# A change to a kernel

A Trainium2 kernel in raw Bass. Each change is traced through the code before it is run; then its result is given, and at the end why.

## The inputs

From the reference program:

~~~python
D_MODEL = 1024
BATCH = 1
SEQ = 256
DEPTH = 2
N_MIXERS = 2
SB_HEADS = 16
SB_HEAD_DIM = D_MODEL // SB_HEADS
SB_BLOCK = 128
RET_HEADS = 4
RET_QK_DIM = D_MODEL // RET_HEADS
RET_V_DIM = 2 * D_MODEL // RET_HEADS
RET_CHUNK = 128
ROPE_BASE = 10000.0
MLP_HIDDEN = 4 * D_MODEL
RMS_EPS = 1e-6
GN_EPS = 1e-6
N_SB_LAYERS = (DEPTH + N_MIXERS - 1) // N_MIXERS
N_RET_LAYERS = DEPTH // N_MIXERS
F32 = jnp.float32
N_A_LAYERS = DEPTH // 2
N_B_LAYERS = DEPTH - N_A_LAYERS
EPS = 1e-6
NEG_INF = -1e30
ROPE_THETA = 10000.0
GLA_HEADS = 4
GLA_DK = D_MODEL // (2 * GLA_HEADS)
GLA_DV = D_MODEL // GLA_HEADS
GLA_GATE_RANK = 16
GLA_TAU = 16.0
GLA_CHUNK = 64
GLA_IN = 2 * GLA_HEADS * GLA_DK + 2 * GLA_HEADS * GLA_DV + GLA_GATE_RANK
NSA_HEADS = 16
NSA_KV_HEADS = 4
NSA_GROUP = NSA_HEADS // NSA_KV_HEADS
NSA_HEAD_DIM = D_MODEL // NSA_HEADS
CMP_BLOCK = 32
CMP_STRIDE = 16
CMP_HIDDEN = 4 * NSA_HEAD_DIM
SEL_BLOCK = 64
SEL_TOPK = 16
WINDOW = 512
NSA_QCHUNK = 32
FFN_DIM = 2816
def setup_inputs(seed=0):
    out = dict(first_inputs(seed))
    for name, value in second_inputs(seed + 1).items():
        if name != "x":
            out[name + "_2"] = value
    return out
def setup_inputs(seed=0):
    import zlib
    import numpy as np
    out = dict(_drawn_inputs(seed))
    spreads = {}
    factors = {'norm_ffn_2': 3.129,
     'gla_norm_2': 4.837,
     'kv_norm_2': 8.0,
     'cmp_pe_k_2': 64.0,
     'cmp_pe_v_2': 64.0,
     'ffn_conv_b_2': 3.095,
     'norm_final_2': 8.678}
    for name, (base, spread) in spreads.items():
        noise = np.random.default_rng([zlib.crc32(name.encode()), seed]).standard_normal(out[name].shape)
        drawn = base * np.exp(spread * noise) if base else spread * noise
        out[name] = __import__('jax').numpy.asarray(drawn.astype(out[name].dtype))
    for name, factor in factors.items():
        out[name] = (out[name] * factor).astype(out[name].dtype)
    return out
~~~

## The kernel

This version passes the check below. Parts that the changes do not touch are left out, as marked.

~~~python
import numpy as np
import concourse.bass as bass
from concourse import mybir
F32 = mybir.dt.float32
F32R = mybir.dt.float32r
I32 = mybir.dt.int32
ALU = mybir.AluOpType
ACT = mybir.ActivationFunctionType
AX = mybir.AxisListType
T = 256
D = 1024
P = 128
TT = T // P
KT = D // P
PIECE = 2048
RING = 3
EPS = 1e-6
NEG = -1e30
SB_HEADS, RET_HEADS, GLA_HEADS, NSA_HEADS, NSA_KV = 16, 4, 4, 16, 4
MLP_C = 4 * D // 512
FFN_TILES = 2816 // P
FFN_C = FFN_TILES // 2
CMP = 16
SOFT_CAP = 30.0
GAINS = 9
S_GAIN = 0
S_CONV = S_GAIN + GAINS * KT
S_BALPHA = S_CONV + 2 * FFN_TILES * 8
S_W2K = S_BALPHA + 4
S_W2V = S_W2K + 2 * P
S_PE = S_W2V + 2 * 64
S_ALPHA = S_PE + 2 * 16
S_ID = S_ALPHA + 512
S_TOTAL = S_ID + P
N_LOW = KT * 16
N_GATE = KT * 48
N_TOTAL = N_LOW + N_GATE + 80
TAB = 1100
C_NTRI, C_NONE = 0, P
C_COS, C_SIN = 0, T
C_LEVEL = 0
C_RCOS, C_RSIN, C_SWAP, C_CAUSAL = 0, T, 2 * T, 2 * T + P
C_CADD = C_CAUSAL + 384
C_CMUL = C_CADD + TT * CMP
C_BD = C_CMUL + TT * CMP
DECAY = RET_HEADS * 384
G_SB = 0
G_MLP = (16, 80)
G_RET = 48
G_GLA = 112
G_FFN = (128, 179)
G_NSA = 161
G_END = 212
ARENA = 17408
def build(nc, ws, small, narrow, tables, decay, rows, x_in, out):
    from contextlib import ExitStack
    ctx = ExitStack()
    with ctx:
        def sb(name, shape, dt=F32):
            return ctx.enter_context(nc.sbuf_tensor(name, shape, dt))
        def sem(name):
            return ctx.enter_context(nc.semaphore(name))
        ring = sb("ring", [P, RING, PIECE])
        w_hi, w_lo = sb("w_hi", [P, RING, PIECE], F32R), sb("w_lo", [P, RING, PIECE], F32R)
        h = sb("h", [P, TT, D])
        x_hi, x_lo = sb("x_hi", [P, KT, T], F32R), sb("x_lo", [P, KT, T], F32R)
        y_hi, y_lo = sb("y_hi", [P, 12, T], F32R), sb("y_lo", [P, 12, T], F32R)
        n_hi, n_lo = sb("n_hi", [P, N_TOTAL], F32R), sb("n_lo", [P, N_TOTAL], F32R)
        sm = sb("sm", [P, S_TOTAL])
        tab = sb("tab", [P, TAB])
        rowg = sb("rowg", [P, D])
        stat = sb("stat", [P, 96])
        power = sb("power", [P, 16])
        arena = sb("arena", [P, ARENA])
        ps = ctx.enter_context(nc.psum_tensor("ps", [P, 8, 512], F32))
        ident = sm[:, S_ID:S_ID + P]
        ssq, msq, rstd = stat[:, 0:2], stat[:, 2:4], stat[:, 4:6]
        ss8, ms8, rs8 = stat[:, 8:16], stat[:, 16:24], stat[:, 24:32]
        mv = stat[:, 32:48].rearrange("p (i c) -> p i c", c=2)
        bn = stat[:, 48:96].rearrange("p (i c) -> p i c", c=6)
        def region(at, *dims):
            n = int(np.prod(dims))
            assert at + n <= ARENA, (at, n)
            v = arena[:, at:at + n]
            if len(dims) == 2:
                v = v.rearrange("p (a b) -> p a b", b=dims[1])
            if len(dims) == 3:
                v = v.rearrange("p (a b c) -> p a b c", b=dims[1], c=dims[2])
            return v
        xs = region(0, TT, D)
        narrow_raw = region(2048, N_TOTAL)
        relu, square = region(2048, 2, 512), region(5120, 2, 512)
        conv = region(3072, 2, 2, T)
        silu, prod = region(4096, 2, T), region(4608, 2, T)
        sb_q, sb_k, sb_v = region(0, KT, T), region(2048, KT, T), region(4096, TT, D)
        sb_e = region(8192, 3 * 2, 384).rearrange("p (s i) n -> p s i n", i=2)
        sb_s, sb_a = region(10496, 2, 2, 384), region(12032, 2, 2, 384)
        rt_q, rt_k = region(0, KT, T), region(2048, KT, T)
        rt_v, rt_g = region(4096, TT, 2 * D), region(8192, TT, 2 * D)
        rt_s = region(12288, RET_HEADS, 384)
# ... lines 101 to 107 left out
        def gl_level(v, j):
            return v.rearrange("p a t -> p (a t)").rearrange("p (b n) -> p b n", n=2 << j)
# ... lines 110 to 125 left out
        ns_v = region(10368, TT, 512)
        ns_q, ns_qr = region(11392, KT, T), region(13440, KT, T)
        ns_k, ns_t1 = region(15488, 2, 2, T), region(4608, 2, 2, T)
        ns_p = region(15488, 2, 2, 384)
        ns_cs, ns_cp = region(2048, TT, 16, CMP), region(2560, 4, P)
        ns_pre, ns_gt = region(7296, 2, T), region(7808, T)
        ns_xh = y_hi[:, 0:8, :].rearrange("p a t -> p (a t)")[:, 0:1920].rearrange("p (i l n) -> p i l n", i=2, n=60)
        ns_xl = y_lo[:, 0:8, :].rearrange("p a t -> p (a t)")[:, 0:1920].rearrange("p (i l n) -> p i l n", i=2, n=60)
        ns_xhf, ns_xlf = (y[:, 0:8, :].rearrange("p a t -> p (a t)") for y in (y_hi, y_lo))
        loaded, narrow_in = sem("small_loaded"), sem("narrow_loaded")
        x_loaded = [sem(f"x_loaded{t}") for t in range(TT)]
        half_done = sem("first_token_tile_done")
        tab_in, row_in = sem("tables_loaded"), sem("row_loaded")
        weights_in = [sem(f"weights_in{s}") for s in range(RING)]
        hi_ready, lo_ready = sem("piece_hi"), sem("piece_lo")
        done = sem("piece_done")
        n_ready = sem("narrow_split")
        ss_ready, ms_ready, rstd_ready = sem("sumsq_ready"), sem("meansq_ready"), sem("rstd_ready")
        xs_ready, xt_done = sem("xs_ready"), sem("norm_transposed")
        xT_hi, xT_lo = sem("xT_hi"), sem("xT_lo")
        h_ready = sem("h_ready")
        pow_ready = sem("power_ready")
        act_step, dve_step = sem("act_step"), sem("dve_step")
        stored = sem("stored")
        def bank(u):
            return 4 + u % 3
        def plus(n, turn, each):
            return n if turn is None else turn * each + n
        class Hidden:
            def __init__(self, g0, chunks, dn, rounds):
                self.g0, self.chunks, self.dn, self.rounds = g0, chunks, dn, rounds
            def up(self, c):
                return self.g0 + (2 * c if c < 2 else 4 + self.dn + (c - 2) * (2 + self.dn))
            def down(self, c):
                return self.g0 + 4 if c == 0 else self.g0 + 4 + self.dn + (c - 1) * (2 + self.dn) + \
                    (2 if c < self.chunks - 1 else 0)
            def run(self, eng, up, down):
                up(0, None)
                up(1, None)
                down(0, None)
                with eng.Fori(0, self.rounds) as turn:
                    for c in range(2, 5):
                        up(c, turn)
                        down(c - 1, turn)
                for c in range(2 + 3 * self.rounds, self.chunks):
                    up(c, None)
                    down(c - 1, None)
                down(self.chunks - 1, None)
            @property
            def each(self):
                return 3 * (2 + self.dn)
        mlp_h = [Hidden(g, MLP_C, 2, 2) for g in G_MLP]
        ffn_h = [Hidden(g, FFN_C, 1, 3 - n) for n, g in enumerate(G_FFN)]
        H_AT = [0, 4, 8, 12, 16, 18, 22, 26, 30, 34]
        XS_OF = {0: 0, 1: 1, 2: 2, 3: 3, 5: 4, 6: 5, 7: 6, 8: 7}
        XT_OF = {0: 0, 1: 1, 2: 2, 3: 3, 5: 4, 6: 5, 7: 6, "7b": 7, 8: 8}
        WARM = {1: 2, 2: 2, 3: 2, 5: 7, 6: 2, 7: 2, 8: 2}
        GAIN_OF = {0: 0, 1: 1, 2: 2, 3: 3, 5: 4, 6: 5, 7: 6, "7b": 7, 8: 8}
# ... lines 184 to 270 left out
        def _(sp):
            for t in range(TT):
                sp.dma_start(h[:, t, :], x_in[t * P:(t + 1) * P, :]).then_inc(x_loaded[t], 16)
            def stream(g, turn=None):
                if turn is not None or g >= RING:
                    sp.wait_ge(lo_ready, plus(g - RING + 1, turn, RING))
                src = ws[g] if turn is None else ws[bass.ds(turn * RING + g, 1), :, :].rearrange("a p n -> p (a n)")
                sp.dma_start(ring[:, g % RING, :], src).then_inc(weights_in[g % RING], 16)
            for g in range(RING):
                stream(g)
            turns = (G_END - RING) // RING
            with sp.Fori(0, turns) as turn:
                for g in range(RING, 2 * RING):
                    stream(g, turn)
            for g in range(RING + turns * RING, G_END):
                stream(g)
            for t in range(TT):
                sp.wait_ge(xs_ready, 2 * len(XS_OF) + t + 1)
                sp.dma_start(out[t * P:(t + 1) * P, :], xs[:, t, :]).then_inc(stored, 16)
            sp.wait_ge(stored, 16 * TT)
        @block.gpsimd
        def _(pool):
            gp = nc.gpsimd
            gp.memset(power[:, :], -0.5).then_inc(pow_ready, 1)
            pool.wait_ge(pow_ready, 1)
            def norm_power(n):
                for t in range(TT):
                    pool.wait_ge(ms_ready, 2 * n + t + 1)
                    gp.tensor_tensor(rstd[:, t:t + 1], msq[:, t:t + 1], power[:, 0:1], ALU.pow).then_inc(rstd_ready, 1)
            norm_power(0)
            def below(v):
                for d in (v[:, :, 0:P], v[:, :, T:384]):
                    r = gp.affine_select(out=d, in_=d, compare_op=ALU.is_gt, fill=0.0, base=0,
                                         pattern=[[0, 2], [1, P]], channel_multiplier=-1)
                return r
            def sp_mask(p):
                pool.wait_ge(sb_softplus, p + 1)
                below(sb_s[:, p % 2]).then_inc(sb_masked, 1)
            sp_mask(0)
            sp_mask(1)
            for p in range(8):
                pool.wait_ge(sb_weights, p + 1)
# ... lines 313 to 317 left out
            for u in range(8):
# ... lines 319 to 321 left out
                pool.wait_ge(ret_freed, u + 1)
                gp.tensor_tensor(v[:, 0, :], a[:, 0:T], b[:, T:2 * T], ALU.subtract)
                gp.tensor_tensor(v[:, 1, :], b[:, 0:T], a[:, T:2 * T], ALU.add).then_inc(ret_qk, 1)
            for hd in range(RET_HEADS):
                pool.wait_ge(ret_var, hd + 1)
                gp.tensor_tensor(rs8[:, 2 * hd:2 * hd + 2], ms8[:, 2 * hd:2 * hd + 2], power[:, 0:2], ALU.pow)\
                  .then_inc(ret_rstd, 1)
            norm_power(3)
# ... lines 330 to 332 left out
            for t in range(TT):
                r = gp.memset(gl_a[t][:, :, :], 0.0)
            r.then_inc(gla_tree_zero, 1)
            for j in range(8):
                n = 2 << j
                pool.wait_ge(gla_decay, j + 1)
                w, k = gl_level(gl_w[j], j)[:, :, 0:n // 2], gl_level(gl_k, j)[:, :, 0:n // 2]
                gp.tensor_tensor(w, w, k, ALU.mult).then_inc(gla_w_keys, 1)
            pool.wait_ge(row_in, 32)
            for t in range(TT):
                pool.wait_ge(gla_silu, t + 1)
                gp.tensor_tensor(gl_r[:, t, :], gl_r[:, t, :], rowg[:, :], ALU.mult).then_inc(gla_gate, 1)
            for t in range(TT):
                pool.wait_ge(gla_meansq, t + 1)
                gp.tensor_tensor(rs8[:, 4 * t:4 * t + 4], ms8[:, 4 * t:4 * t + 4], power[:, 0:4], ALU.pow)\
                  .then_inc(gla_rstd, 1)
            norm_power(6)
            def ffn(n):
                freed, ready, base, tap, sl, pr, hh = ffn_s[n]
                st = ffn_h[n]
                def up(c, turn):
                    for u in (2 * c, 2 * c + 1):
                        pool.wait_ge(sl, plus(u + 1, turn, 6))
                        gp.tensor_tensor(prod[:, u % 2, :], silu[:, u % 2, :], conv[:, u % 2, 1, :], ALU.mult)\
                          .then_inc(pr, 1)
                        pool.wait_ge(hh, plus(u + 1, turn, 6))
                        i = 4 * (c % 3) + u % 2
                        gp.tensor_tensor(y_lo[:, i, :], prod[:, u % 2, :], y_hi[:, i, :].bitcast(F32), ALU.subtract)\
                          .then_inc(ready, 1)
                st.run(pool, up, lambda c, turn: None)
# ... lines 363 to 366 left out
            for d in range(2):
                gp.memset(ns_kd[d][64 - 64 * d:128 - 64 * d, :, :, :], 0.0).then_inc(nsa_kd_zero, 1)
            pool.wait_ge(nsa_kd_zero, 2)
            pool.wait_ge(nsa_blocks, 2)
            rcos = tab[:, C_RCOS:C_RCOS + T].unsqueeze(1).broadcast_to([P, 2, T])
            for i in range(6):
                pool.wait_ge(nsa_freed, 4 if i < 2 else 6 + i)
                dst, raw = (ns_t1[:, i, :, :], ns_k[:, i, :, :]) if i < 2 else \
                    (ns_qr[:, 2 * (i - 2):2 * (i - 2) + 2, :], ns_q[:, 2 * (i - 2):2 * (i - 2) + 2, :])
                gp.tensor_tensor(dst, raw, rcos, ALU.mult).then_inc(nsa_cos_product, 1)
            for it in range(16):
                pool.wait_ge(nsa_coef, it + 1)
                for t in range(2):
                    v = ns_s[:, it % 3, :, P * t:P * t + P * (t + 1)]
                    f = ns_f[:, it % 2, :, t:t + 1].broadcast_to([P, 2, P * (t + 1)])
                    r = gp.tensor_tensor(v, v, f, ALU.mult)
                r.then_inc(nsa_p, 1)
            norm_power(8)
# ... lines 385 to 387 left out
        def _(pe):
            mm = nc.tensor.matmul
            def keep_clock(count, b=7):
                for _ in range(count):
                    mm(ps[:, b, :], ident, sm[:, 0:512], start=True, stop=True, skip_group_check=True)
            def norm(n):
                if n in WARM:
                    keep_clock(WARM[n])
                for t in range(TT):
                    if n in XS_OF:
                        pe.wait_ge(xs_ready, 2 * XS_OF[n] + t + 1)
                    for k in range(KT):
                        r = nc.tensor.transpose(ps[:, 4 + k // 2, (k % 2) * T + t * P:(k % 2) * T + (t + 1) * P],
                                                xs[:, t, k * P:(k + 1) * P], ident)
                        if t == 1 and k % 2 == 1:
                            r.then_inc(xt_done, 1)
            def x_tiles(n, k):
                if k % 2 == 0:
                    pe.wait_ge(xT_lo, 4 * XT_OF[n] + k // 2 + 1)
            def split(g, turn=None, each=0):
                pe.wait_ge(lo_ready, plus(g + 1, turn, each))
            def mm3(o, lh, ll, rh, rl, start, stop):
                mm(o, lh, rh, start=start, stop=False, skip_group_check=True)
                mm(o, lh, rl, start=False, stop=False, skip_group_check=True)
                return mm(o, ll, rh, start=False, stop=stop, skip_group_check=True)
            def transposed(g, u, freed, first=None, turn=None, each=0, units=0):
                split(g, turn, each)
# ... lines 415 to 417 left out
                for j in range(2):
                    for k in range(KT):
                        if first is not None and j == 0:
                            x_tiles(first, k)
                        c = k * 256 + j * P
                        r = mm3(ps[:, bank(u), j * T:(j + 1) * T], w_hi[:, s, c:c + P], w_lo[:, s, c:c + P],
                                x_hi[:, k, :], x_lo[:, k, :], k == 0, k == KT - 1)
                r.then_inc(done, 1)
            def natural(g, u, freed):
                for e in range(2):
                    split(g + e)
                    s = (g + e) % RING
                    for t in range(TT):
                        if e == 0 and u + t >= 3:
                            pe.wait_ge(freed, u + t - 2)
                        for k in range(4):
                            x = 4 * e + k
                            r = mm3(ps[:, bank(u + t), :], x_hi[:, x, t * P:(t + 1) * P], x_lo[:, x, t * P:(t + 1) * P],
                                    w_hi[:, s, k * 512:(k + 1) * 512], w_lo[:, s, k * 512:(k + 1) * 512],
                                    x == 0, x == KT - 1)
                    r.then_inc(done, 1)
            def accumulate(g, tiles, first, last, turn=None, each=0):
                split(g, turn, each)
                s = g % RING
                order = [(k, j) for k in range(2) for j in range(4)]
                for k, j in sorted(order, key=lambda kj: kj[1]) if last else order:
                    t, c = j // 2, k * D + (j % 2) * 512
                    r = mm3(ps[:, j, :], y_hi[:, tiles[k], t * P:(t + 1) * P], y_lo[:, tiles[k], t * P:(t + 1) * P],
                            w_hi[:, s, c:c + 512], w_lo[:, s, c:c + 512], first and k == 0, last and k == 1)
                    if last and (k, j) == (1, 1):
                        r.then_inc(half_done, 1)
                r.then_inc(done, 1)
            def hidden(n, st, freed, ready):
                def up(c, turn):
                    for i in range(2):
                        transposed(st.up(c) + i, 2 * c + i, freed, first=n if c + i == 0 else None,
                                   turn=turn, each=st.each, units=6)
                def down(c, turn):
                    pe.wait_ge(ready, plus(2 * c + 2, turn, 6))
                    for i in range(st.dn):
                        accumulate(st.down(c) + i, (4 * (c % 3) + 2 * i, 4 * (c % 3) + 2 * i + 1), c == 0 and i == 0,
                                   c == st.chunks - 1 and i == st.dn - 1, turn, st.each)
                st.run(pe, up, down)
            def transpose_pair(b, src, g):
                for k in range(2):
                    for t in range(TT):
                        r = nc.tensor.transpose(ps[:, b, k * T + t * P:k * T + (t + 1) * P],
                                                src[:, t, (2 * g + k) * P:(2 * g + k + 1) * P], ident)
                return r
            pe.wait_ge(loaded, 16)
            norm(0)
            for u in range(8):
                transposed(G_SB + u, u, sb_freed, first=0 if u == 0 else None)
            for c in range(2):
                natural(G_SB + 8 + 2 * c, 8 + 2 * c, sb_freed)
            ntri, none = tab[:, C_NTRI:C_NTRI + P], tab[:, C_NONE:C_NONE + P]
            def sb_z_(p):
                if p == 0:
                    pe.wait_ge(tab_in, 16)
                    pe.wait_ge(sb_freed, 12)
                if p >= 3:
                    pe.wait_ge(sb_weights, p - 2)
                for i in range(2):
                    b, o = 2 + 2 * (p % 3) + i, 64 * i
                    mm(ps[:, b, 0:T], sb_k[o:o + 64, p, 0:P], sb_q[o:o + 64, p, :], start=True, stop=True,
                       skip_group_check=True)
                    r = mm(ps[:, b, T:384], sb_k[o:o + 64, p, P:T], sb_q[o:o + 64, p, P:T], start=False, stop=True,
                           skip_group_check=True)
                r.then_inc(sb_z, 1)
            def sb_sum(p):
                pe.wait_ge(sb_masked, p + 1)
                for i in range(2):
                    b, s = 2 + 2 * (p % 3) + i, sb_s[:, p % 2, i, :]
                    mm(ps[:, b, 0:T], ntri, s[:, 0:T], start=False, stop=True, skip_group_check=True)
                    mm(ps[:, b, P:T], none, s[:, T:384], start=False, stop=True, skip_group_check=True)
                    r = mm(ps[:, b, T:384], ntri, s[:, T:384], start=False, stop=True, skip_group_check=True)
                r.then_inc(sb_summed, 1)
            def sb_av(p):
                pe.wait_ge(sb_wmasked, p + 1)
                if p >= 2:
                    pe.wait_ge(sb_out_copied, p - 1)
                for i in range(2):
                    c, a = (2 * p + i) * 64, sb_a[:, p % 2, i, :]
                    o = ps[64 * i:64 * i + 64, p % 2, :]
                    mm(o[:, 0:T], sb_v[:, 0, c:c + 64], a[:, 0:T], start=True, stop=False, skip_group_check=True)
                    r = mm(o[:, P:T], sb_v[:, 1, c:c + 64], a[:, T:384], start=False, stop=True, skip_group_check=True)
                r.then_inc(sb_out, 1)
            for p in range(3):
# ... lines 506 to 522 left out
            def ret_score():
                for hd in range(RET_HEADS):
                    for k in range(2):
                        mm(ps[:, hd, 0:T], rt_k[:, 2 * hd + k, 0:P], rt_q[:, 2 * hd + k, :], start=k == 0, stop=k == 1)
                    for k in range(2):
                        r = mm(ps[:, hd, T:384], rt_k[:, 2 * hd + k, P:T], rt_q[:, 2 * hd + k, P:T],
                               start=k == 0, stop=k == 1)
                    r.then_inc(ret_scores, 1)
            def ret_out(hd):
                for t in range(TT):
                    i = 2 * hd + t
                    if i >= 4:
                        pe.wait_ge(ret_o_free, i - 3)
                    r = mm(ps[:, i % 4, :], rt_s[:, hd, t * P:(t + 1) * P], rt_v[:, 0, hd * 512:(hd + 1) * 512],
                           start=True, stop=t == 0)
                    if t == 1:
                        r = mm(ps[:, i % 4, :], rt_s[:, hd, T:384], rt_v[:, 1, hd * 512:(hd + 1) * 512],
                               start=False, stop=True)
                    r.then_inc(ret_o, 1)
            for c in range(8):
# ... lines 543 to 649 left out
            def ns_swap(i):
                pe.wait_ge(nsa_freed, 9 + i)
                src = ns_k[:, i, :, :] if i < 2 else ns_q[:, 2 * (i - 2):2 * (i - 2) + 2, :]
                mm(ps[:, bank(11 + i), :], swap, src, start=True, stop=True).then_inc(nsa_small_proj, 1)
            for i in range(3):
                if i == 2:
# ... lines 656 to 670 left out
            def ns_hidden_t():
                for i in range(2):
                    pe.wait_ge(nsa_inner_hidden, i + 1)
                    for c in range(2):
                        r = nc.tensor.transpose(ps[:, 2 + i, 256 + c * 64:256 + c * 64 + 60],
                                                ns_pre[0:60, i, c * P:(c + 1) * P], ident[0:60, 0:60])
                    r.then_inc(nsa_hidden, 1)
            def ns_cmp_kv():
                pe.wait_ge(nsa_gelu, 3)
                for c in range(2):
                    r = mm(ps[:, 2, 384:448], sm[:, S_W2K + c * P:S_W2K + (c + 1) * P], ns_h[:, 2, c, :],
                           start=c == 0, stop=c == 1)
                r.then_inc(nsa_cmp_kv, 1)
                for g in range(2):
                    for c in range(2):
                        r = mm(ps[:, 3, 384 + g * 64:384 + (g + 1) * 64], ns_hv[:, g, c, :],
                               sm[:, S_W2V + c * 64:S_W2V + (c + 1) * 64], start=c == 0, stop=c == 1)
                r.then_inc(nsa_cmp_kv, 1)
            def ns_cmp_qk():
                pe.wait_ge(nsa_kc, 1)
                pe.wait_ge(nsa_vbd, 2)
                pe.wait_ge(nsa_pT_copied, 3)
                for t in range(TT):
                    for pr in range(NSA_HEADS // 2):
                        c = t * T + pr * 2 * CMP
                        r = mm(ps[:, 7, c:c + 2 * CMP], ns_q[:, pr, t * P:(t + 1) * P], ns_kc[:, pr // 2, :],
                               start=True, stop=True)
                r.then_inc(nsa_cmp_scores, 1)
                pe.wait_ge(nsa_cmp_scores_copied, 1)
            def ns_cmp_t():
                pe.wait_ge(nsa_cmp_p, 1)
                pe.wait_ge(nsa_pT_copied, 9)
                for i in range(4):
                    r = nc.tensor.transpose(ps[:, 7, i * P:(i + 1) * P],
                                            ns_cs[:, i % 2, 8 * (i // 2):8 * (i // 2) + 8, :], ident)
                r.then_inc(nsa_cmp_pT, 1)
                pe.wait_ge(nsa_cmp_pT_copied, 1)
            def ns_cmp_v():
                for pr in range(NSA_HEADS // 2):
                    mm(ps[:, pr // 2, (pr % 2) * T:(pr % 2 + 1) * T], ns_vbd[:, pr // 4, 2 * (pr % 4):2 * (pr % 4) + 2, :],
                       ns_cp[:, 2 * (pr // 4):2 * (pr // 4) + 2, :], start=False, stop=False, skip_group_check=True)
            def ns_qk_(it):
                br, pr = it // 8, it % 8
# ... lines 714 to 719 left out
                for i in range(2):
                    kd, q = ns_kd[i][:, br, pr // 2, :], ns_qr[:, pr, :]
                    mm(ps[:, 4 + i, 0:P], q[:, 0:P], kd[:, 0:P], start=True, stop=True)
                    r = mm(ps[:, 4 + i, P:384], q[:, P:T], kd, start=True, stop=True)
                r.then_inc(nsa_scores, 1)
            def ns_t_(it):
                pe.wait_ge(nsa_p, it + 1)
                for i in range(2):
                    for j in range(3):
                        r = nc.tensor.transpose(ps[:, 6 + i, j * P:(j + 1) * P],
                                                ns_s[:, it % 3, i, j * P:(j + 1) * P], ident)
                r.then_inc(nsa_pT, 1)
            def ns_pv_(it):
                br, pr = it // 8, it % 8
                pe.wait_ge(nsa_pT_copied, it + 1)
                for i in range(2):
                    v = ns_v[:, :, br * 256 + (pr // 2) * 64:br * 256 + (pr // 2) * 64 + 64]
                    p_ = ns_p[:, it % 2, i, :]
                    o = ps[64 * i:64 * i + 64, pr // 2, (pr % 2) * T:(pr % 2 + 1) * T]
                    first = br == 0 and pr % 2 == 0
                    mm(o, v[:, 0, :], p_[:, 0:T], start=first, stop=False, skip_group_check=True)
                    r = mm(o[:, P:T], v[:, 1, :], p_[:, T:384], start=False, stop=br == 1, skip_group_check=True)
                return r
            ns_qk_(0)
# ... lines 744 to 753 left out
                if it == 9:
                    ns_cmp_t()
                ns_t_(it)
                if it == 1:
                    ns_cmp_kv()
                if it == 9:
                    ns_cmp_v()
            ns_pv_(15).then_inc(nsa_o, 1)
            keep_clock(3)
            pe.wait_ge(nsa_oT_lo, 4)
            for i in range(4):
                accumulate(G_NSA + 14 + i, (2 * i, 2 * i + 1), i == 0, i == 3)
            norm(8)
            hidden(8, ffn_h[1], ffn_s[1][0], ffn_s[1][1])
        @block.scalar
        def _(act):
            A = nc.scalar.activation
            steps = [0]
            act.dma_start(sm[:, :], small).then_inc(loaded, 16)
            def link(ins):
                steps[0] += 1
                ins.then_inc(act_step, 1)
                act.wait_ge(act_step, steps[0])
            def sumsq(n):
                for t in range(TT):
                    if n == 0:
                        act.wait_ge(x_loaded[t], 16)
                    else:
                        act.wait_ge(h_ready, H_AT[n] - (2 if n != 5 else 1) * (1 - t))
                    A(xs[:, t, :], h[:, t, :], ACT.Square, accum_out=ssq[:, t:t + 1]).then_inc(ss_ready, 1)
            def hi(g, turn=None, each=0):
                s = g % RING
                act.wait_ge(weights_in[s], 16 * (g // RING + 1) + (0 if turn is None else turn * (16 * each // RING)))
                A(w_hi[:, s, :], ring[:, s, :], ACT.Copy).then_inc(hi_ready, 1)
            def refill(g, turn=None, each=0):
                if g + RING < G_END:
                    act.wait_ge(done, plus(g + 1, turn, each))
                    hi(g + RING, turn, each)
            def norm_tiles(n):
                i = XT_OF[n]
                for b in range(4):
                    act.wait_ge(xt_done, 4 * i + b + 1)
                    for k in (2 * b, 2 * b + 1):
                        c = S_GAIN + GAIN_OF[n] * KT + k
                        r = A(x_hi[:, k, :], ps[:, 4 + b, (k % 2) * T:(k % 2 + 1) * T], ACT.Copy, scale=sm[:, c:c + 1])
                    r.then_inc(xT_hi, 1)
            def norm(n, g):
                sumsq(n)
                refill(g)
                norm_tiles(n)
            def evac(u, g, dst, freed, func=ACT.Copy, scale=1.0, after=None):
                if after is not None:
                    act.wait_ge(freed, after)
                act.wait_ge(done, g + 1)
                A(dst, ps[:, bank(u), :], func, scale=scale).then_inc(freed, 1)
# ... lines 809 to 811 left out
                def up(c, turn):
                    for u in (2 * c, 2 * c + 1):
                        g = st.up(c) + u % 2
                        act.wait_ge(done, plus(g + 1, turn, st.each))
                        if u >= 2:
                            act.wait_ge(ready, plus(u - 1, turn, 6))
                        A(relu[:, u % 2, :], ps[:, bank(u), :], ACT.Relu).then_inc(freed, 1)
                        act.wait_ge(freed, plus(u + 1, turn, 6))
                        i = 4 * (c % 3) + 2 * (u % 2)
                        A(y_hi[:, i:i + 2, :], relu[:, u % 2, :].rearrange("p (a t) -> p a t", t=T), ACT.Square)\
                            .then_inc(hh, 1)
                        refill(g, turn, st.each)
                def down(c, turn):
                    for i in range(st.dn - (c == st.chunks - 1)):
                        refill(st.down(c) + i, turn, st.each)
                st.run(act, up, down)
            def ffn(n):
                freed, ready, base, tap, sl, pr, hh = ffn_s[n]
                st = ffn_h[n]
                col = S_CONV + n * FFN_TILES * 8
                def par(u, j, turn):
                    c = col + 8 * u + j
                    return sm[:, c:c + 1] if turn is None else sm[:, bass.ds(turn * 48 + c, 1)]
                def up(c, turn):
                    for u in (2 * c, 2 * c + 1):
# ... lines 837 to 840 left out
                        for e in range(2):
                            r = A(conv[:, u % 2, e, :], ps[:, bank(u), e * T:(e + 1) * T], ACT.Identity,
                                  scale=par(u, 4 + e, turn), bias=par(u, 6 + e, turn))
                        r.then_inc(base, 1)
                        refill(g, turn, st.each)
                        act.wait_ge(freed, plus(u + 1, turn, 6))
                        A(silu[:, u % 2, :], conv[:, u % 2, 0, :], ACT.Silu).then_inc(sl, 1)
                        act.wait_ge(pr, plus(u + 1, turn, 6))
                        A(y_hi[:, 4 * (c % 3) + u % 2, :], prod[:, u % 2, :], ACT.Copy).then_inc(hh, 1)
                def down(c, turn):
                    for i in range(st.dn - (c == st.chunks - 1)):
                        refill(st.down(c) + i, turn, st.each)
                st.run(act, up, down)
            sumsq(0)
            hi(0)
            act.dma_start(narrow_raw, narrow).then_inc(narrow_in, 16)
            act.dma_start(tab[:, :], tables[0]).then_inc(tab_in, 16)
            act.dma_start(rowg[:, :], rows[0:1, :].partition_broadcast(P)).then_inc(row_in, 16)
            act.wait_ge(loaded, 16)
            norm_tiles(0)
            for g in range(1, RING):
                hi(g)
            act.wait_ge(narrow_in, 16)
            A(n_hi[:, :], narrow_raw, ACT.Copy).then_inc(n_ready, 1)
            for u in range(8):
                if u == 4:
                    act.wait_ge(n_ready, 2)
                evac(u, G_SB + u, (sb_q if u < 4 else sb_k)[:, 2 * (u % 4):2 * (u % 4) + 2, :], sb_freed,
                     scale=0.125 if u < 4 else 1.0)
                refill(G_SB + u)
            for c in range(2):
                refill(G_SB + 8 + 2 * c)
                for t in range(TT):
                    evac(8 + 2 * c + t, G_SB + 9 + 2 * c, sb_v[:, t, c * 512:(c + 1) * 512], sb_freed)
                refill(G_SB + 9 + 2 * c)
            def sb_soft(p):
                e = sb_e[:, p % 3, :, :]
                act.wait_ge(sb_clipped, p + 1)
                A(e, e, ACT.Exp).then_inc(sb_exp, 1)
                act.wait_ge(sb_exp, p + 1)
                A(e, e, ACT.Ln, bias=1.0).then_inc(sb_log, 1)
            def sb_hi(p):
                act.wait_ge(sb_out, p + 1)
                A(y_hi[:, p, :], ps[:, p % 2, 0:T], ACT.Copy).then_inc(sb_out_hi, 1)
# ... lines 885 to 906 left out
            def ret_scale(hd):
                act.wait_ge(ret_rstd, hd + 1)
                for t in range(TT):
                    v = rt_g[:, t, hd * 512:(hd + 1) * 512]
                    A(v, v, ACT.Copy, scale=rs8[:, 2 * hd + t:2 * hd + t + 1]).then_inc(ret_y, 1)
# ... lines 912 to 1020 left out
            def ns_gelu_square():
                for i in range(2):
                    act.wait_ge(nsa_hidden, i + 1)
                    x = ps[:, 2 + i, 256:384].rearrange("p (c n) -> p c n", n=64)[:, :, 0:60]
                    A(ns_h[:, i, :, 0:60], x, ACT.Square).then_inc(nsa_square, 1)
            def ns_gelu_tanh():
                for i in range(2):
                    act.wait_ge(nsa_inner, i + 1)
                    A(ns_h[:, i, :, 0:60], ns_h[:, i, :, 0:60], ACT.Tanh, scale=0.7978845608028654).then_inc(nsa_tanh, 1)
            def ns_cmp_keys():
                act.wait_ge(nsa_cmp_kv, 2)
                for o in range(2):
                    r = A(ns_kc[64 * o:64 * o + 64, :, CMP * o:CMP * o + CMP],
                          ps[64 * o:64 * o + 64, 2, 384:448].rearrange("p (a n) -> p a n", n=CMP), ACT.Copy, scale=0.5)
                r.then_inc(nsa_kc, 1)
            def ns_exp(it):
                act.wait_ge(nsa_max, it + 1)
                for i in range(2):
                    for t in range(2):
                        v = ns_s[:, it % 3, i, P * t:P * t + P * (t + 1)]
                        r = A(v, v, ACT.Exp, bias=ns_m[:, it % 2, i, t:t + 1], accum_out=ns_l[:, it % 2, i, t:t + 1])
                r.then_inc(nsa_exp, 1)
            def ns_copy(it):
                act.wait_ge(nsa_pT, it + 1)
                A(ns_p[:, it % 2, :, :], ps[:, 6:8, 0:384], ACT.Copy).then_inc(nsa_pT_copied, 1)
# ... lines 1046 to 1075 left out
        def _(dve):
            V = nc.vector
            steps, residuals = [0], [0]
            def link(ins):
                steps[0] += 1
                ins.then_inc(dve_step, 1)
                dve.wait_ge(dve_step, steps[0])
            def mean_square(n, t):
                dve.wait_ge(ss_ready, 2 * n + t + 1)
                V.tensor_scalar(msq[:, t:t + 1], ssq[:, t:t + 1], 1.0 / D, EPS, ALU.mult, ALU.add).then_inc(ms_ready, 1)
            def lo(g, turn=None, each=0):
                s = g % RING
                dve.wait_ge(hi_ready, plus(g + 1, turn, each))
                V.tensor_tensor(w_lo[:, s, :], ring[:, s, :], w_hi[:, s, :].bitcast(F32), ALU.subtract).then_inc(lo_ready, 1)
            def refill(g, turn=None, each=0):
                if g + RING < G_END:
                    lo(g + RING, turn, each)
            def norm_tiles(n):
                i = XT_OF[n]
                for b in range(4):
                    dve.wait_ge(xT_hi, 4 * i + b + 1)
                    for k in (2 * b, 2 * b + 1):
                        c = S_GAIN + GAIN_OF[n] * KT + k
                        r = V.scalar_tensor_tensor(x_lo[:, k, :], ps[:, 4 + b, (k % 2) * T:(k % 2 + 1) * T],
                                                   sm[:, c:c + 1], x_hi[:, k, :].bitcast(F32), ALU.mult, ALU.subtract)
                    r.then_inc(xT_lo, 1)
            def scaled(n):
                for t in range(TT):
                    if t:
                        mean_square(n, t)
                    dve.wait_ge(rstd_ready, 2 * n + t + 1)
                    V.tensor_scalar(xs[:, t, :], h[:, t, :], rstd[:, t:t + 1], None, ALU.mult).then_inc(xs_ready, 1)
            def norm(n, *late):
                scaled(n)
                norm_tiles(n)
                for g in late:
                    refill(g)
            def y_pair(i, b, ready):
                V.tensor_tensor(y_lo[:, i:i + 2, :], ps[:, b, :].rearrange("p (a t) -> p a t", t=T),
                                y_hi[:, i:i + 2, :].bitcast(F32), ALU.subtract).then_inc(ready, 1)
            def natural_norm(n, row, dst, ready):
                dve.wait_ge(row_in, 16 * (row + 1))
                for t in range(TT):
                    if t:
                        mean_square(n, t)
                    dve.wait_ge(rstd_ready, 2 * n + t + 1)
                    V.scalar_tensor_tensor(dst[:, t, :], h[:, t, :], rstd[:, t:t + 1], rowg[:, :],
                                           ALU.mult, ALU.mult).then_inc(ready, 1)
            def residual(n, g):
                for j in range(4):
                    if j == 0:
                        residuals[0] += 1
                        dve.wait_ge(half_done, residuals[0])
                    if j == 2:
                        mean_square(n, 0)
                        dve.wait_ge(done, g + 1)
                    v = h[:, j // 2, (j % 2) * 512:(j % 2 + 1) * 512]
                    V.tensor_tensor(v, ps[:, j, :], v, ALU.add).then_inc(h_ready, 1)
# ... lines 1134 to 1136 left out
                def up(c, turn):
                    for u in (2 * c, 2 * c + 1):
                        dve.wait_ge(freed, plus(u + 1, turn, 6))
                        v = relu[:, u % 2, :]
                        V.tensor_tensor(square[:, u % 2, :], v, v, ALU.mult).then_inc(sq, 1)
                        dve.wait_ge(sq, plus(u + 1, turn, 6))
                        dve.wait_ge(hh, plus(u + 1, turn, 6))
                        i = 4 * (c % 3) + 2 * (u % 2)
                        V.tensor_tensor(y_lo[:, i:i + 2, :], square[:, u % 2, :].rearrange("p (a t) -> p a t", t=T),
                                        y_hi[:, i:i + 2, :].bitcast(F32), ALU.subtract).then_inc(ready, 1)
                        refill(st.up(c) + u % 2, turn, st.each)
                def down(c, turn):
                    if c < st.chunks - 1:
                        for i in range(st.dn):
                            refill(st.down(c) + i, turn, st.each)
                st.run(dve, up, down)
            def ffn(n):
                freed, ready, base, tap, sl, pr, hh = ffn_s[n]
                st = ffn_h[n]
                col = S_CONV + n * FFN_TILES * 8
                def par(u, j, turn):
                    c = col + 8 * u + j
                    return sm[:, c:c + 1] if turn is None else sm[:, bass.ds(turn * 48 + c, 1)]
                def up(c, turn):
                    for u in (2 * c, 2 * c + 1):
# ... lines 1162 to 1168 left out
                            v = conv[:, u % 2, e, 2:T]
                            r = V.scalar_tensor_tensor(v, ps[:, bank(u), e * T:(e + 1) * T - 2], par(u, e, turn), v,
                                                       ALU.mult, ALU.add)
                        r.then_inc(freed, 1)
                        refill(st.up(c) + u % 2, turn, st.each)
                def down(c, turn):
                    if c < st.chunks - 1:
                        for i in range(st.dn):
                            refill(st.down(c) + i, turn, st.each)
                st.run(dve, up, down)
            mean_square(0, 0)
            scaled(0)
            lo(0)
            dve.wait_ge(loaded, 16)
            norm_tiles(0)
            for g in range(1, RING):
                lo(g)
            dve.wait_ge(n_ready, 1)
            V.tensor_tensor(n_lo[:, :], narrow_raw, n_hi[:, :].bitcast(F32), ALU.subtract).then_inc(n_ready, 1)
            def banks(p):
                b = 2 + 2 * (p % 3)
                return ps[:, b:b + 2, 0:384]
            def clip(p):
                dve.wait_ge(sb_z, p + 1)
                V.tensor_scalar(sb_e[:, p % 3, :, :], banks(p), SOFT_CAP, None, ALU.min).then_inc(sb_clipped, 1)
            def softplus(p):
                dve.wait_ge(sb_log, p + 1)
                V.tensor_tensor(sb_s[:, p % 2, :, :], banks(p), sb_e[:, p % 3, :, :], ALU.max).then_inc(sb_softplus, 1)
            def out_copy(p):
                dve.wait_ge(sb_out_hi, p + 1)
                V.tensor_tensor(y_lo[:, p, :], ps[:, p % 2, 0:T], y_hi[:, p, :].bitcast(F32), ALU.subtract).then_inc(sb_out_copied, 1)
            for g in range(12):
                refill(G_SB + g)
            clip(0)
            clip(1)
            softplus(0)
            clip(2)
# ... lines 1206 to 1232 left out
            def ret_norm(hd):
                dve.wait_ge(ret_freed, 18 + 2 * hd)
                for i in (2 * hd, 2 * hd + 1):
                    dve.wait_ge(ret_o, i + 1)
                    link(V.bn_stats(bn[:, i, :], ps[:, i % 4, :]))
                    link(V.bn_aggr(mv[:, i, :], bn[:, i, :]))
                    v = rt_g[:, i % 2, hd * 512:(hd + 1) * 512]
                    V.scalar_tensor_tensor(v, ps[:, i % 4, :], mv[:, i, 0:1], v, ALU.subtract, ALU.mult)\
                     .then_inc(ret_o_free, 1)
                V.tensor_scalar(ms8[:, 2 * hd:2 * hd + 2], mv[:, 2 * hd:2 * hd + 2, 1], EPS, None, ALU.add)\
                 .then_inc(ret_var, 1)
# ... lines 1244 to 1362 left out
            def ns_sin(i):
                dve.wait_ge(nsa_small_proj, 3 + i)
                dve.wait_ge(nsa_freed, 11 + i)
                V.tensor_tensor(ns_t2[:, :, :], ps[:, bank(11 + i), :].rearrange("p (a t) -> p a t", t=T), rsin,
                                ALU.mult).then_inc(nsa_freed, 1)
                dve.wait_ge(nsa_freed, 12 + i)
                dve.wait_ge(nsa_cos_product, i + 1)
# ... lines 1370 to 1384 left out
            def ns_gelu_inner():
                for i in range(2):
                    x = ps[:, 2 + i, 256:384].rearrange("p (c n) -> p c n", n=64)[:, :, 0:60]
                    a = ns_h[:, i, :, 0:60]
                    dve.wait_ge(nsa_square, i + 1)
                    link(V.tensor_scalar(a, a, 0.044715, 1.0, ALU.mult, ALU.add))
                    V.tensor_tensor(a, x, a, ALU.mult).then_inc(nsa_inner, 1)
# ... lines 1392 to 1408 left out
            def ns_cmp_values():
                dve.wait_ge(nsa_cmp_kv, 2)
                for g in range(2):
                    V.tensor_tensor(ns_vbd[:, g, :, :],
                                    ps[:, 3, 384 + g * 64:384 + (g + 1) * 64].unsqueeze(1).broadcast_to([P, 8, 64]),
                                    tab[:, C_BD:C_BD + 8].unsqueeze(2).broadcast_to([P, 8, 64]), ALU.mult).then_inc(nsa_vbd, 1)
# ... lines 1415 to 1417 left out
            def cmask(c, t):
                return tab[:, c + t * CMP:c + (t + 1) * CMP].unsqueeze(1).broadcast_to([P, 16, CMP])
            def ns_cmp_scores():
                dve.wait_ge(nsa_cmp_scores, 1)
                for t in range(TT):
                    r = V.tensor_tensor(ns_cs[:, t, :, :],
                                        ps[:, 7, t * T:(t + 1) * T].rearrange("p (h n) -> p h n", n=CMP),
                                        cmask(C_CADD, t), ALU.add)
                r.then_inc(nsa_cmp_scores_copied, 1)
            def ns_cmp_shift():
                dve.wait_ge(nsa_cmp_scores_copied, 1)
                link(V.tensor_reduce(cm, c3, AX.X, ALU.max))
                V.tensor_tensor(c3, c3, cm.unsqueeze(2).broadcast_to([P, 32, CMP]), ALU.subtract).then_inc(nsa_cmp_shifted, 1)
            def ns_cmp_p():
                dve.wait_ge(nsa_cmp_exp, 1)
                link(V.tensor_reduce(cl, c3, AX.X, ALU.add))
                link(V.reciprocal(cl, cl))
                link(V.tensor_tensor(ns_cl[:, :, :], ns_cl[:, :, :], ns_gate[:, :, 0:16], ALU.mult))
                for t in range(TT):
                    r = V.tensor_tensor(ns_cs[:, t, :, :], ns_cs[:, t, :, :], cmask(C_CMUL, t), ALU.mult)
                link(r)
                V.tensor_tensor(c3, c3, cl.unsqueeze(2).broadcast_to([P, 32, CMP]), ALU.mult).then_inc(nsa_cmp_p, 1)
# ... lines 1440 to 1452 left out
            def ns_coef(it):
                dve.wait_ge(nsa_exp, it + 1)
                l, f = ns_l[:, it % 2, :, :], ns_f[:, it % 2, :, :]
                link(V.reciprocal(f, l))
                br, pr = it // 8, it % 8
                g = ns_gate[:, :, 16 * (br + 1) + 2 * pr:16 * (br + 1) + 2 * pr + 2].rearrange("p t h -> p h t")
                V.tensor_tensor(f, f, g, ALU.mult).then_inc(nsa_coef, 1)
# ... lines 1460 to 1528 left out
def kernel(**inputs):
# ... lines 1530 to 1533 left out
    def cols(w, c):
        ws.append(w[:, c].reshape(KT, P, 256).transpose(1, 0, 2).reshape(P, PIECE))
    def both(w, c0):
        for r in (0, 512):
            ws.append(w[r:r + 512, c0:c0 + 512].reshape(4, P, 512).transpose(1, 0, 2).reshape(P, PIECE))
    def rows_(w, r):
        ws.append(w[r:r + 256].reshape(2, P, D).transpose(1, 0, 2).reshape(P, PIECE))
    def hidden(up, down, chunks, dn):
        def down_(c):
            for i in range(dn):
                rows_(down, 256 * (dn * c + i))
        for c in range(chunks):
            for ix in up(c):
                cols(*ix)
            if c:
                down_(c - 1)
        down_(chunks - 1)
    def mlp(n):
        w = a["w_mlp_up"][n]
        hidden(lambda c: [(w, slice(512 * c + 256 * i, 512 * c + 256 * (i + 1))) for i in range(2)],
               a["w_mlp_down"][n], MLP_C, 2)
    def ffn(n):
        w, f = a["ffn_w_up_2"][n], FFN_TILES * P
        hidden(lambda c: [(w, np.concatenate([s * f + u * P + np.arange(P) for s in range(2)]))
                          for u in (2 * c, 2 * c + 1)], a["ffn_w_down_2"][n], FFN_C, 1)
    def mixer(w, n_cols, n_both, out):
        for j in range(n_cols):
            cols(w, slice(256 * j, 256 * (j + 1)))
        for j in range(n_both):
            both(w, 256 * n_cols + 512 * j)
        for r in range(0, out.shape[0], 256):
            rows_(out, r)
# ... lines 1566 to 1585 left out
    small = np.zeros((P, S_TOTAL), np.float32)
# ... lines 1587 to 1609 left out
    aps = {k: nc.dram_tensor(k, v.shape, mybir.dt.from_np(v.dtype), kind="ExternalInput").ap()
           for k, v in arrays.items()}
    out = nc.dram_tensor("out", (T, D), F32, kind="ExternalOutput").ap()
# ... lines 1613 to 1616 left out
~~~

## The check

Each version is built for the chip and then run in the instruction-level simulator with its race detector on. The run must end, and the outputs must be finite and agree with the reference within bounds. A version can fail by a data race, a semaphore race, a deadlock, NaN or inf, wrong values, a read of memory that it has not written, or a refusal by the build. The simulator fills memory that was never written with NaN and refuses most reads of bytes that still belong to an earlier tile.

## Change 1, to the kernel above

~~~diff
--- before.py
+++ after.py
@@ -24,14 +24,14 @@
 SOFT_CAP = 30.0
 GAINS = 9
 S_GAIN = 0
-S_CONV = S_GAIN + GAINS * KT
+S_ID = S_GAIN + GAINS * KT
+S_CONV = S_ID + P
 S_BALPHA = S_CONV + 2 * FFN_TILES * 8
 S_W2K = S_BALPHA + 4
 S_W2V = S_W2K + 2 * P
 S_PE = S_W2V + 2 * 64
 S_ALPHA = S_PE + 2 * 16
-S_ID = S_ALPHA + 512
-S_TOTAL = S_ID + P
+S_TOTAL = S_ALPHA + 512
 N_LOW = KT * 16
 N_GATE = KT * 48
 N_TOTAL = N_LOW + N_GATE + 80
@@ -71,6 +71,7 @@
         rowg = sb("rowg", [P, D])
         stat = sb("stat", [P, 96])
         power = sb("power", [P, 16])
+        warm = sb("warm", [P, P])
         arena = sb("arena", [P, ARENA])
         ps = ctx.enter_context(nc.psum_tensor("ps", [P, 8, 512], F32))
         ident = sm[:, S_ID:S_ID + P]
@@ -144,7 +145,7 @@
         xs_ready, xt_done = sem("xs_ready"), sem("norm_transposed")
         xT_hi, xT_lo = sem("xT_hi"), sem("xT_lo")
         h_ready = sem("h_ready")
-        pow_ready = sem("power_ready")
+        pow_ready, warm_ready, rest_loaded = sem("power_ready"), sem("warm_ready"), sem("small_rest_loaded")
         act_step, dve_step = sem("act_step"), sem("dve_step")
         stored = sem("stored")
         def bank(u):
@@ -291,6 +292,7 @@
         @block.gpsimd
         def _(pool):
             gp = nc.gpsimd
+            gp.memset(warm[:, :], 0.0).then_inc(warm_ready, 1)
             gp.memset(power[:, :], -0.5).then_inc(pow_ready, 1)
             pool.wait_ge(pow_ready, 1)
             def norm_power(n):
@@ -464,6 +466,9 @@
                         r = nc.tensor.transpose(ps[:, b, k * T + t * P:k * T + (t + 1) * P],
                                                 src[:, t, (2 * g + k) * P:(2 * g + k + 1) * P], ident)
                 return r
+            pe.wait_ge(warm_ready, 1)
+            for _ in range(16):
+                mm(ps[:, 3, 0:P], warm[:, :], warm[:, :], start=True, stop=True, skip_group_check=True)
             pe.wait_ge(loaded, 16)
             norm(0)
             for u in range(8):
@@ -473,6 +478,7 @@
             ntri, none = tab[:, C_NTRI:C_NTRI + P], tab[:, C_NONE:C_NONE + P]
             def sb_z_(p):
                 if p == 0:
+                    pe.wait_ge(rest_loaded, 16)
                     pe.wait_ge(tab_in, 16)
                     pe.wait_ge(sb_freed, 12)
                 if p >= 3:
@@ -769,7 +775,7 @@
         def _(act):
             A = nc.scalar.activation
             steps = [0]
-            act.dma_start(sm[:, :], small).then_inc(loaded, 16)
+            act.dma_start(sm[:, 0:S_CONV], small[:, 0:S_CONV]).then_inc(loaded, 16)
             def link(ins):
                 steps[0] += 1
                 ins.then_inc(act_step, 1)
@@ -856,11 +862,13 @@
             act.dma_start(narrow_raw, narrow).then_inc(narrow_in, 16)
             act.dma_start(tab[:, :], tables[0]).then_inc(tab_in, 16)
             act.dma_start(rowg[:, :], rows[0:1, :].partition_broadcast(P)).then_inc(row_in, 16)
+            act.dma_start(sm[:, S_CONV:S_TOTAL], small[:, S_CONV:S_TOTAL]).then_inc(rest_loaded, 16)
             act.wait_ge(loaded, 16)
             norm_tiles(0)
             for g in range(1, RING):
                 hi(g)
             act.wait_ge(narrow_in, 16)
+            act.wait_ge(rest_loaded, 16)
             A(n_hi[:, :], narrow_raw, ACT.Copy).then_inc(n_ready, 1)
             for u in range(8):
                 if u == 4:
@@ -1184,6 +1192,7 @@
             for g in range(1, RING):
                 lo(g)
             dve.wait_ge(n_ready, 1)
+            dve.wait_ge(rest_loaded, 16)
             V.tensor_tensor(n_lo[:, :], narrow_raw, n_hi[:, :].bitcast(F32), ALU.subtract).then_inc(n_ready, 1)
             def banks(p):
                 b = 2 + 2 * (p % 3)
~~~

### Trace

1. The hunks, in diff order.
   - Constants: `S_ID` moves to just after the gains, `S_CONV` and everything after it shift, and `S_TOTAL` ends at `S_ALPHA + 512`.
   - New SBUF tensor `warm`, [P, P] F32.
   - Two new semaphores, `warm_ready` and `rest_loaded`.
   - Pool: memset of `warm`, incrementing `warm_ready`.
   - PE: a wait on `warm_ready`, then 16 matmuls into bank 3, columns 0:128, before the `loaded` wait.
   - PE: `sb_z_(0)` waits for `rest_loaded`.
   - ACT: the first DMA now covers only `sm[:, 0:S_CONV]`.
   - ACT: a later DMA loads `sm[:, S_CONV:S_TOTAL]`; a `rest_loaded` wait precedes the `n_hi` copy.
   - DVE: a `rest_loaded` wait before the `n_lo` subtraction.

2. Layout in numbers.
   - `GAINS * KT` = 72, so `S_ID` = 72 and `S_CONV` = 200.
   - `2 * FFN_TILES * 8` = 352, giving `S_BALPHA` = 552, `S_W2K` = 556, `S_W2V` = 812, `S_PE` = 940, `S_ALPHA` = 972 and `S_TOTAL` = 1484.
   - The old total was 72+352+4+256+128+32+512+128 = 1484, so the size is the same.
   - The ranges are disjoint and contiguous. The two DMAs cover 0:200 and 200:1484, with no gap or overlap.
   - The host lines that fill `small` are left out. Whether they take the identity slot by `S_ID:S_ID + P` is not shown.

3. Space, in bytes per partition, since `arena` is large.
   - `ring`, `w_hi`, `w_lo`: 3 × 24576 = 73728.
   - `h` 8192, making 81920. `x_hi`, `x_lo` 16384, making 98304. `y_hi`, `y_lo` 24576, making 122880.
   - `n_hi`, `n_lo`: `N_TOTAL` = 128+384+80 = 592, so 4736, making 127616.
   - `sm` 5936, making 133552. `tab` 4400, making 137952. `rowg` 4096, making 142048.
   - `stat` 384 and `power` 64, making 142496. `arena` 69632, making 212128.
   - `warm` adds 512, making 212640.
   - The Trainium skill's SBUF page gives 224 KiB less 16 KiB of descriptor scratch, about 208 KiB = 212992. That leaves at most a few hundred bytes.
   - If each tensor were rounded to 32 bytes, `sm` and `tab` would add 16 each: 212672, still below. The margin is thin but positive on the printed allocations.

4. Pool memsets. `gp.memset(warm[:, :], 0.0).then_inc(warm_ready, 1)` precedes the memset of `power`. `pool.wait_ge(pow_ready, 1)` still covers `power`, the only one of the two that Pool reads. The two memsets touch different tensors. `warm_ready` has one increment and one threshold, 1, so no other event can meet the wait.

5. The warm matmuls. Both operands are `warm[:, :]`, F32 in SBUF and 128×128; the output is 128 F32 columns of PSUM in bank 3, all legal. Is `warm` written first? The PE line `pe.wait_ge(warm_ready, 1)` stands in front, and the memset covers all 128×128 elements. Each product is 0, hence finite.

6. Does bank 3 collide with another engine or leave harmful bits?
   - `norm(0)` transposes into banks 4 to 7, since `4 + k // 2` runs over 4..7. Projection units use `bank(u)`, 4 to 6.
   - The next shown user of bank 3 is `sb_z_(0)` with i = 1: `b = 2 + 0 + 1 = 3`. Its first matmul has `start=True` on 0:256.
   - The Trainium skill's PSUM page says a first matmul clears the written bits of the whole bank in the quadrants it writes. Columns 0:128, marked by the warm runs, are therefore cleared and overwritten.
   - The `T:384` matmul has `start=False` and finds clear bits, so it overwrites as before.
   - DVE reads that bank only in `clip(0)`, behind `sb_z`. Matmuls complete in program order, so the warm writes have ended by then.

7. Readers of `sm` before the second load.
   - PE: `ident` is columns 72:200, inside the first DMA. `pe.wait_ge(loaded, 16)` still precedes `norm(0)`, and `norm(0)` uses only `ident` and `xs`.
   - ACT `norm_tiles(0)` reads scale columns 0..7 after `act.wait_ge(loaded, 16)`.
   - DVE `norm_tiles(0)` reads the same columns after `dve.wait_ge(loaded, 16)`.
   - All are below 200.

8. `keep_clock` reads `sm[:, 0:512]`, which spans both loads. Can it run before `rest_loaded`? `norm(n)` calls it only `if n in WARM`, and WARM has no key 0. `norm(0)` therefore skips it. The other printed calls lie far past `sb_z_`. In the left-out PE lines after the projections, the first `sb_z_` is p = 0, whose body starts with `pe.wait_ge(rest_loaded, 16)`. Any call after that is ordered, and the warm-up before `loaded` reads `warm`, not `sm`.

9. Later readers of columns 200 and up.
   - PE: `S_W2K` and `S_W2V` in `ns_cmp_kv`, behind `sb_z_(0)` on the same sequencer.
   - ACT: `par` reads 200 + 176n + 8u + j, after the wait placed before `n_hi`.
   - DVE: `par` and its other uses come after the wait placed before `n_lo`.
   - The dynamic form `bass.ds(turn * 48 + c, 1)` advances from the new base. The last unit for n = 1 is u = 21, at most 200+176+168+7 = 551, which is below `S_BALPHA` = 552.
   - Pool has no wait of its own. No printed Pool line reads `sm`, and its later work depends on PE, ACT and DVE results produced after their waits.

10. The DMA counts. `loaded` receives one 16 and `rest_loaded` one 16, each from one DMA, so partial completions of two transfers cannot mix. The second DMA writes 200:1484 while `norm_tiles(0)` and the transposes read 0:200: different bytes. The sources are column slices of the [P, 1484] DRAM tensor with matching shapes. Each load has 128 short rows, nowhere near 65,535 descriptors per engine.

11. Can the new waits form a cycle? ACT issues the rest DMA before its own `act.wait_ge(loaded, 16)`, and nothing in front of it waits on PE: `sumsq(0)` needs `x_loaded`, and `hi(0)` needs `weights_in[0]`. The DMA completes by itself. ACT before `n_hi`, DVE before `n_lo` and PE in `sb_z_(0)` then go on. `warm_ready` comes from Pool's first instruction, which waits on nothing. Two extra semaphores raise no visible shortage, though the whole list is not printed.

12. Forecast. No fault was found in the printed code. The riskiest new access is the split reading of `sm`, above all `keep_clock` over 0:512. It is closed by `norm(0)` being outside WARM and by `pe.wait_ge(rest_loaded, 16)`. The residual risks are the thin space margin and the unseen host packing. The version is expected to pass.

Verdict before the run: it passes the check (chance of passing: 89 in 100).

### Result

The version passed the check. It also gave the right result on a Trainium2 chip.

## Why change 1 passed

A near version failed with a semaphore race:

~~~text
SemaphoreRace: Activation (I-7598) increments semaphore 100:small_loaded from 16 to 32 and is not ordered after PE (I-488)'s wait for it >= 16, which can be met by Activation (I-7588) (incremented it to 16) and also by this update: on hardware the wait may pass after either.
~~~

From that version to this one:

~~~diff
--- before.py
+++ after.py
@@ -146,5 +146,5 @@
         xT_hi, xT_lo = sem("xT_hi"), sem("xT_lo")
         h_ready = sem("h_ready")
-        pow_ready, warm_ready = sem("power_ready"), sem("warm_ready")
+        pow_ready, warm_ready, rest_loaded = sem("power_ready"), sem("warm_ready"), sem("small_rest_loaded")
         act_step, dve_step = sem("act_step"), sem("dve_step")
         stored = sem("stored")
@@ -479,5 +479,5 @@
             def sb_z_(p):
                 if p == 0:
-                    pe.wait_ge(loaded, 32)
+                    pe.wait_ge(rest_loaded, 16)
                     pe.wait_ge(tab_in, 16)
                     pe.wait_ge(sb_freed, 12)
@@ -863,5 +863,5 @@
             act.dma_start(tab[:, :], tables[0]).then_inc(tab_in, 16)
             act.dma_start(rowg[:, :], rows[0:1, :].partition_broadcast(P)).then_inc(row_in, 16)
-            act.dma_start(sm[:, S_CONV:S_TOTAL], small[:, S_CONV:S_TOTAL]).then_inc(loaded, 16)
+            act.dma_start(sm[:, S_CONV:S_TOTAL], small[:, S_CONV:S_TOTAL]).then_inc(rest_loaded, 16)
             act.wait_ge(loaded, 16)
             norm_tiles(0)
@@ -869,5 +869,5 @@
                 hi(g)
             act.wait_ge(narrow_in, 16)
-            act.wait_ge(loaded, 32)
+            act.wait_ge(rest_loaded, 16)
             A(n_hi[:, :], narrow_raw, ACT.Copy).then_inc(n_ready, 1)
             for u in range(8):
@@ -1193,5 +1193,5 @@
                 lo(g)
             dve.wait_ge(n_ready, 1)
-            dve.wait_ge(loaded, 32)
+            dve.wait_ge(rest_loaded, 16)
             V.tensor_tensor(n_lo[:, :], narrow_raw, n_hi[:, :].bitcast(F32), ALU.subtract).then_inc(n_ready, 1)
             def banks(p):
~~~

The easiest place to break this change was the count that releases readers of `sm[:, 0:S_CONV]`. `sm` now arrives by two DMAs from ACT, and ACT issues the second before any wait on the first.

In the near version both incremented `loaded`. The message names the race: PE's wait for 16 can be met by the first update and also by the update from 16 to 32, which is ordered neither after that wait nor after the first update. The DMA page gives the mechanism on the chip: up to 16 engines each post +1, so two transfers in flight can together reach 16 before the first has fully landed. `norm(0)` could then read an unfinished `ident`, and the first `norm_tiles` unfinished gains. No chip run of the near version is shown (not run).

Here `rest_loaded` counts only the second DMA, so `pe.wait_ge(loaded, 16)` can be met only by the whole first one. Columns from `S_CONV` up are guarded by `wait_ge(rest_loaded, 16)` on PE in `sb_z_(0)`, on ACT before the `n_hi` copy and on DVE before the `n_lo` subtraction. `keep_clock` reads `sm[:, 0:512]`, across both loads, but 0 is not in `WARM`. The warm matmuls wait for `warm_ready`, and their bank 3 bits are cleared by the `start=True` matmul of `sb_z_(0)`.

The trace in hindsight. The forecast was right. Step 10 decided it: "`loaded` receives one 16 and `rest_loaded` one 16", so partial completions cannot mix, which is the fault the near version shows. Steps 7 to 9 place the readers behind the right waits. Step 6 is false where it says "DVE reads that bank only in `clip(0)`": `softplus(0)` also reads bank 3 through `banks(0)`, as do `clip` and `softplus` at p = 3 and 6, and `residual` at j = 3. All come after `sb_z_(0)`, so its conclusion stands. The byte sum 212640 and `sm` column 551 recount correctly. The pass settles the two doubts of step 12: the kernel fitted, and the left-out packing of `small` agrees with the new offsets.

To carry over. When one load is split into two DMAs that can be in flight together, check that each has its own semaphore wherever a wait accepts only the first, and that every reader of the later columns follows a wait on the second.
